# A change to a kernel

A Trainium2 kernel in Tile for eight cores. Each change is traced through the code before it is run; then its result is given, and at the end why.

## The inputs

From the reference program:

~~~python
D_MODEL = 1024
BATCH = 1
SEQ = 512
DEPTH = 2
CHUNK = 128
SGU_GROUPS = 8
SGU_WIDTH = D_MODEL
SGU_GROUP_DIM = SGU_WIDTH // SGU_GROUPS
SB_HEADS = 8
SB_HEAD_DIM = 128
SB_WIDTH = SB_HEADS * SB_HEAD_DIM
Q_BLOCK = 128
D_FF = 4 * D_MODEL
CONV_WIDTH = 3
N_MOD = 6
EPS = 1e-6
IN_COLS = 2 * SGU_WIDTH + 3 * SB_WIDTH + 2 * D_MODEL
kernel_name = "hybrid_sgu_stickbreaking_convffn_trunk"
_drawn_inputs = setup_float32
def setup_float32(seed: int = 0) -> dict:
    key = jax.random.key(0)
    ks = jax.random.split(key, 20)
    L, D = DEPTH, D_MODEL
    nrm = lambda k, shape, sc: jax.random.normal(k, shape, jnp.float32) * sc
    return {
        "x": nrm(ks[0], (BATCH, SEQ, D), 1.0),
        "c": nrm(ks[1], (BATCH, D), 1.0),
        "w_ada": nrm(ks[2], (L, D, N_MOD * D), 0.1 * D ** -0.5),
        "b_ada": nrm(ks[3], (L, N_MOD * D), 0.05),
        "g_pre_mix": 1.0 + nrm(ks[4], (L, D), 0.05),
        "g_post_mix": 1.0 + nrm(ks[5], (L, D), 0.05),
        "g_pre_ffn": 1.0 + nrm(ks[6], (L, D), 0.05),
        "g_post_ffn": 1.0 + nrm(ks[7], (L, D), 0.05),
        "w_in": nrm(ks[8], (L, D, IN_COLS), D ** -0.5),
        "g_sgu": 1.0 + nrm(ks[9], (L, SGU_WIDTH), 0.05),
        "w_spatial": nrm(ks[10], (L, SGU_GROUPS, CHUNK, CHUNK), CHUNK ** -0.5),
        "b_spatial": 1.0 + nrm(ks[11], (L, SGU_GROUPS, CHUNK), 0.1),
        "w_a_out": nrm(ks[12], (L, SGU_WIDTH, D), SGU_WIDTH ** -0.5),
        "w_b_out": nrm(ks[13], (L, SB_WIDTH, D), SB_WIDTH ** -0.5),
        "w_o": nrm(ks[14], (L, D, D), D ** -0.5),
        "w_up": nrm(ks[15], (L, D, 2 * D_FF), D ** -0.5),
        "conv_w": nrm(ks[16], (L, CONV_WIDTH, 2 * D_FF), CONV_WIDTH ** -0.5),
        "conv_b": nrm(ks[17], (L, 2 * D_FF), 0.02),
        "w_down": nrm(ks[18], (L, D_FF, D), D_FF ** -0.5),
    }
def setup_float32(seed=0):
    import zlib
    import numpy as np
    out = dict(_drawn_inputs(seed))
    spreads = {}
    factors = {}
    for name, (base, spread) in spreads.items():
        noise = np.random.default_rng([zlib.crc32(name.encode()), seed]).standard_normal(out[name].shape)
        drawn = base * np.exp(spread * noise) if base else spread * noise
        out[name] = __import__('jax').numpy.asarray(drawn.astype(out[name].dtype))
    for name, factor in factors.items():
        out[name] = (out[name] * factor).astype(out[name].dtype)
    return out
def setup_inputs():
    return {k: jnp.asarray(v).astype(jnp.bfloat16) for k, v in setup_float32(0).items()}
~~~

## The kernel

This version passes the check below.

~~~python
from contextlib import ExitStack
import numpy as np
import ml_dtypes
import concourse.bass as bass
from concourse import mybir
C3 = ("core_a", "core_b", "hbm")
AF = mybir.ActivationFunctionType
ALU = mybir.AluOpType
BF = mybir.dt.bfloat16
F32 = mybir.dt.float32
I32 = mybir.dt.int32
EPS = 1e-6
GROUPS = [list(range(8))]
NOSYNC = mybir.DependencyInfo(mybir.DependencyClass.NoSync, mybir.DependencyReason.DATA)
SYNC = mybir.DependencyInfo(mybir.DependencyClass.Sync, mybir.DependencyReason.DATA)
def input_shard_spec():
    return {
        "w_a_out": (None, None, C3),
        "w_b_out": (None, None, C3),
        "w_o": (None, C3, None),
        "w_down": (None, C3, None),
        "w_spatial": (None, C3, None, None),
        "b_spatial": (None, C3, None),
        "g_sgu": (None, C3),
    }
def _const_table():
    k = np.arange(128)[:, None]
    q = np.arange(128)[None, :]
    ident = (k == q).astype(np.float32)
    tri = -(k >= q).astype(np.float32)
    neg1 = -np.ones((128, 128), np.float32)
    mneg = np.where(q > k, 0.0, -30000.0).astype(np.float32)
    m01 = (q > k).astype(np.float32)
    lower = (q >= k).astype(np.float32)
    oned = np.full((128, 128), 1.0 / 1024, np.float32)
    s16 = (k % 16 == np.arange(16)[None, :]).astype(np.float32)
    t = np.concatenate([ident, tri, neg1, mneg, m01, lower, oned, s16], axis=1)
    return t.astype(ml_dtypes.bfloat16)
def kernel(tc, ins, outs):
    nc = tc.nc
    pid = nc.sync.partition_id()
    V, S, P, T = nc.vector, nc.scalar, nc.gpsimd, nc.tensor
    with (
        tc.sbuf_pool(name="wts", bufs=1) as wp,
        tc.sbuf_pool(name="xch", bufs=1) as xp,
        tc.sbuf_pool(name="wrk", bufs=2) as wk,
        tc.tile_pool(name="drm", bufs=1, space=bass.MemoryType.DRAM) as dp,
        tc.psum_pool(name="pmm", bufs=3) as pmm,
        tc.psum_pool(name="pat", bufs=3) as pat,
        tc.psum_pool(name="ppt", bufs=2) as ppt,
        tc.manual_schedule(),
        ExitStack() as everything,
    ):
        loads, depth, gate = [], [6], []
        def ld(out, in_):
            d = nc.sync.dma_start(out=out, in_=in_)
            if len(loads) >= depth[0]:
                tc.add_manual_dep(d.ins, loads[-depth[0]].ins.name, SYNC, reason="load depth")
            if gate:
                tc.add_manual_dep(d.ins, gate.pop().ins.name, SYNC, reason="load gate")
            loads.append(d)
            return d
        gathered = {n + str(l): xp.tile([128, 8, nt], F32, name=f"e_{n}{l}")
                    for l in range(2) for n, nt in (("a0", 2), ("a1", 4))}
        hmix, hffn, ufa, ata = ([xp.tile([128, 8, 256], BF, name=f"{n}{h}") for h in range(2)]
                                for n in ("hmix", "hffn", "ufa", "ata"))
        stall = [xp.tile([128, 8, 4], F32, name=f"sta{h}") for h in range(2)]
        rcm = [xp.tile([128, 2, 1024], BF, name=f"rcm{h}") for h in range(2)]
        oall = [dp.tile([8, 32, 1024], BF, name=f"oall{h}") for h in range(2)]
        landing = [*gathered.values(), *hmix, *hffn, *ufa, *ata, *stall, *rcm, *oall]
        cc = everything.enter_context(tc.collective(replica_groups=GROUPS, shared_outs=[t[:] for t in landing], sems=34))
        sems = iter(cc.sems)
        def exchange(out, in_, pattern, acquire, a2a=False):
            s = next(sems)
            inc = cc.remote_dma_broadcast_einops(out, in_, remote_sem=s, **{"rearrange" if a2a else "repeat": pattern})
            cc.wait_inc(s, inc, acquire=[acquire])
        ctab = nc.inline_tensor(_const_table(), name="ctab")
        cst = wp.tile([128, 128 * 7 + 16], BF, name="cst")
        crow = wp.tile([128, 8], BF, name="crow")
        ld(crow[:], ins["c"][0].rearrange("(p k) -> p k", k=8))
        ada0, ada1 = [None, None], [None, None]
        def load_ada0(l):
            ada0[l] = wp.tile([128, 8, 256], BF, name=f"ada0_{l}", tag="ada0")
            src = ins["w_ada"][l, :, 0:2048].rearrange("(p k) (r c) -> p k r c", k=8, r=8)
            ld(ada0[l][:], src[:, :, bass.ds(pid, 1), :].rearrange("p k r c -> p k (r c)"))
        def load_ada1(l):
            ada1[l] = wp.tile([128, 8, 512], BF, name=f"ada1_{l}", tag="ada1")
            src = ins["w_ada"][l, :, 2048:6144].rearrange("(p k) (r c) -> p k r c", k=8, r=8)
            for h in range(2):
                ld(ada1[l][:, 4 * h:4 * h + 4], src[:, 4 * h:4 * h + 4, bass.ds(pid, 1), :].rearrange("p k r c -> p k (r c)"))
        load_ada0(0)
        x0 = wp.tile([32, 2, 1024], BF, name="x0")
        ld(x0[:], ins["x"][0].rearrange("(h r t) d -> r t h d", h=2, r=8)[bass.ds(pid, 1)].rearrange("r t h d -> (r t) h d"))
        nc.scalar.dma_start(out=cst[:], in_=ctab[:, :])
        ident, tri, neg1, mneg, m01, lower, oned = (cst[:, 128 * i:128 * i + 128] for i in range(7))
        s16 = cst[:, 896:912]
        rows = wp.tile([64, 128], BF, name="rows")
        rows2 = wp.tile([128, 128], BF, name="rows2")
        cvr = wp.tile([16, 512], BF, name="cvr")
        wsp = wp.tile([128, 2, 128], BF, name="wsp")
        bsp = wp.tile([128, 2, 128], BF, name="bsp")
        nc.sync.dma_start(out=rows2[0:96, :], in_=ins["b_ada"].rearrange("l (k c) -> (l k) c", c=128))
        for v, nm, q in ((0, "g_pre_mix", nc.scalar), (1, "g_post_mix", nc.scalar), (2, "g_pre_ffn", nc.gpsimd), (3, "g_post_ffn", nc.gpsimd)):
            q.dma_start(out=rows[16 * v:16 * v + 16, :], in_=ins[nm].rearrange("l (k c) -> (l k) c", c=128))
        S.preload_act_table_set("gelu_and_others")
        kon = wp.tile([128, 33], F32, name="kon")
        V.memset(kon[:, 0:32], -0.5)
        V.memset(kon[:, 32:33], EPS)
        nc.gpsimd.dma_start(out=rows2[96:98, :], in_=ins["g_sgu"][:, :])
        nc.gpsimd.dma_start(out=wsp[:], in_=ins["w_spatial"][:, 0].rearrange("l t s -> t l s"))
        win = [wp.tile([128, 8, 7, 128], BF, name=f"win{l}", tag=f"win{l}") for l in range(2)]
        wao = [wp.tile([128, 8, 128], BF, name=f"wao{l}") for l in range(2)]
        wbo = [wp.tile([128, 8, 128], BF, name=f"wbo{l}") for l in range(2)]
        woo = [wp.tile([128, 1024], BF, name=f"woo{l}") for l in range(2)]
        wup = [wp.tile([128, 8, 2, 512], BF, name="wup0"), None]
        wdn = [wp.tile([128, 4, 1024], BF, name=f"wdn{l}") for l in range(2)]
        def load_win(l):
            v = ins["w_in"][l].rearrange("(k p) (s r c) -> p k s r c", p=128, s=7, r=8)
            for s in (1, 4, 0, 5, 6, 2, 3):
                ld(win[l][:, :, s], v[:, :, s, bass.ds(pid, 1), :].rearrange("p k r c -> p k (r c)"))
        def load_mix(l):
            ld(wao[l][:], ins["w_a_out"][l].rearrange("(k p) n -> p k n", p=128))
            ld(wbo[l][:], ins["w_b_out"][l].rearrange("(k p) n -> p k n", p=128))
            ld(woo[l][:], ins["w_o"][l])
        def load_ffn(l):
            if l == 1:
                wup[1] = wp.tile([128, 8, 2, 512], BF, name="wup1", tag="win0")
            v = ins["w_up"][l].rearrange("(k p) (s r c) -> p k s r c", p=128, s=2, r=8)
            for k in range(0, 8, 2):
                for s in range(2):
                    ld(wup[l][:, k:k + 2, s], v[:, k:k + 2, s, bass.ds(pid, 1), :].rearrange("p k r c -> p k (r c)"))
            for j in range(0, 4, 2):
                ld(wdn[l][:, j:j + 2], ins["w_down"][l].rearrange("(j p) n -> p j n", p=128)[:, j:j + 2])
        depth[0] = 2
        load_win(0)
        nc.sync.dma_start(out=bsp[:], in_=ins["b_spatial"].rearrange("l o t -> o l t").broadcast_to([128, 2, 128]))
        nc.sync.dma_start(out=cvr[0:12, :], in_=ins["conv_w"].rearrange("l kk (s r f) -> (l kk s) r f", s=2, r=8)[
            :, bass.ds(pid, 1)].rearrange("a r f -> a (r f)"))
        nc.sync.dma_start(out=cvr[12:16, :], in_=ins["conv_b"].rearrange("l (s r f) -> (l s) r f", s=2, r=8)[
            :, bass.ds(pid, 1)].rearrange("a r f -> a (r f)"))
        load_ada1(0)
        depth[0] = 3
        load_mix(0)
        load_ffn(0)
        rT = wp.tile([128, 64], F32, name="rT")
        rT2 = wp.tile([128, 98], F32, name="rT2")
        cvT = wp.tile([128, 16, 4], F32, name="cvT")
        wst = wp.tile([128, 2, 128], BF, name="wst")
        def small_first():
            pr2 = pmm.tile([128, 98], F32, name="pr2", tag="mm")
            T.matmul(pr2[:], rows2[0:98, :], cst[0:98, 0:98], start=True, stop=True)
            V.tensor_copy(rT2[:], pr2[:])
            pr = pmm.tile([128, 64], F32, name="pr", tag="mm")
            T.matmul(pr[:], rows[:], cst[0:64, 0:64], start=True, stop=True)
            V.tensor_copy(rT[:], pr[:])
        def small_wsp():
            pw = pmm.tile([128, 2, 128], F32, name="pw", tag="mm")
            for l in range(2):
                T.matmul(pw[:, l], wsp[:, l], ident, start=True, stop=True)
            V.tensor_tensor(wst[:], pw[:], lower.unsqueeze(1).broadcast_to([128, 2, 128]), ALU.mult)
        def small_conv():
            pc = pmm.tile([128, 4, 16], F32, name="pc", tag="mm")
            for j in range(4):
                T.matmul(pc[:, j], cvr[:, j * 128:j * 128 + 128], cst[0:16, 0:16], start=True, stop=True)
            V.tensor_copy(cvT[:], pc[:].rearrange("p j i -> p i j"))
        def gvec(v, l):
            return rT[:, (v * 2 + l) * 8:(v * 2 + l) * 8 + 8]
        def convw(l, kk):
            o = (l * 3 + kk) * 2
            return cvT[:, o:o + 2].rearrange("p s j -> p (s j)")
        def convb(l):
            return cvT[:, 12 + 2 * l:14 + 2 * l].rearrange("p s j -> p (s j)")
        cth = wp.tile([128, 8], F32, name="cth")
        S.activation(cth[:], crow[:], AF.Tanh, scale=0.5)
        csg = wp.tile([128, 8], F32, name="csg")
        V.tensor_scalar(csg[:], cth[:], 0.5, 0.5, ALU.mult, ALU.add)
        cact = wp.tile([128, 8], BF, name="cact")
        V.tensor_tensor(cact[:], csg[:], crow[:], ALU.mult)
        def ada_piece(w, nt, name):
            ps = pat.tile([128, nt], F32, name="ps_" + name, tag="at")
            for j in range(nt):
                for k in range(8):
                    T.matmul(ps[:, j:j + 1], w[:, k, j * 128:j * 128 + 128], cact[:, k:k + 1],
                             start=k == 0, stop=k == 7)
            mine = xp.tile([128, nt], F32, name="m_" + name)
            V.tensor_copy(mine[:], ps[:])
            every = gathered[name]
            exchange(every[:], mine[:], "R p j -> S p R j", every[:])
            return every[:].rearrange("p r j -> p (r j)")
        mixA, mixB, mixG, ffnA, ffnB, ffnG = ([None, None] for _ in range(6))
        def scale_of(l, raw, off, v, name):
            t0 = wp.tile([128, 8], F32, name=name + "0")
            t1 = wp.tile([128, 8], F32, name=name)
            V.scalar_tensor_tensor(t0[:], raw[0], 1.0, rT2[:, l * 48 + off:l * 48 + off + 8], ALU.add, ALU.add)
            V.tensor_tensor(t1[:], t0[:], gvec(v, l), ALU.mult)
            return t1
        def shift_of(l, raw, off, name):
            t1 = wp.tile([128, 8], F32, name=name)
            V.tensor_tensor(t1[:], raw[0], rT2[:, l * 48 + off:l * 48 + off + 8], ALU.add)
            return t1
        def ada_first(l, e=None):
            e = ada_piece(ada0[l], 2, f"a0{l}") if e is None else e
            mixB[l] = shift_of(l, [e[:, 0:8]], 0, f"mixB{l}")
            mixA[l] = scale_of(l, [e[:, 8:16]], 8, 0, f"mixA{l}")
        def ada_second(l):
            e = ada_piece(ada1[l], 4, f"a1{l}")
            mixG[l] = scale_of(l, [e[:, 0:8]], 16, 1, f"mixG{l}")
            ffnB[l] = shift_of(l, [e[:, 8:16]], 24, f"ffnB{l}")
            ffnA[l] = scale_of(l, [e[:, 16:24]], 32, 2, f"ffnA{l}")
            ffnG[l] = scale_of(l, [e[:, 24:32]], 40, 3, f"ffnG{l}")
        xT = [wp.tile([128, 8, 2, 16], F32, name=f"xT{h}") for h in range(2)]
        ada_first_start = ada_piece(ada0[0], 2, "a00")
        px = [pmm.tile([128, 8, 32], F32, name="px", tag="mm") for h in range(2)]
        for h in range(2):
            for k in range(8):
                T.matmul(px[h][:, k], x0[:, h, k * 128:k * 128 + 128], cst[0:32, 0:32], start=True, stop=True)
        def square(src):
            sq = wk.tile([128, 8, 32], BF, name="sq", tag="sq")
            S.activation(sq[:].rearrange("p k (c t) -> p k c t", c=2), src, AF.Square)
            return sq
        def rstd(sq):
            ps = ppt.tile([128, 32], F32, name="pms", tag="pt")
            for k in range(8):
                T.matmul(ps[:], oned, sq[:, k], start=k == 0, stop=k == 7)
            v = wk.tile([128, 32], F32, name="ms", tag="ms")
            S.activation(v[:], ps[:], AF.Identity, bias=kon[:, 32:33])
            r = wk.tile([128, 32], F32, name="rr", tag="rr")
            P.tensor_tensor(r[:], v[:], kon[:, 0:32], ALU.pow)
            return r
        def bk(vec):
            return vec[:].unsqueeze(2).broadcast_to([128, 8, 32])
        def bt(r):
            return r[:].unsqueeze(1).broadcast_to([128, 8, 32])
        def flat(t):
            return t[:].rearrange("p k c t -> p k (c t)")
        hsend = [xp.tile([128, 8, 32], BF, name=f"hs{h}") for h in range(2)]
        stin = [xp.tile([128, 4], F32, name=f"sti{h}") for h in range(2)]
        ufs = [xp.tile([128, 256], BF, name=f"ufs{h}") for h in range(2)]
        ats = [xp.tile([128, 256], BF, name=f"ats{h}") for h in range(2)]
        pts = [xp.tile([128, 2, 1024], BF, name=f"pts{h}") for h in range(2)]
        kT = [wp.tile([128, 512], BF, name=f"kT{l}") for l in range(2)]
        vb = [wp.tile([128, 4, 128], BF, name=f"vb{l}") for l in range(2)]
        halo = [wp.tile([128, 8, 2], F32, name=f"halo{l}") for l in range(2)]
        def section(w, h, out):
            for k in range(8):
                T.matmul(out, w(k), hmix[h][:, k], start=k == 0, stop=k == 7)
        table = [""]
        def use_table(name):
            if table[0] != name:
                table[0] = name
                if name == "nle":
                    S.preload_act_table_set("natural_log_exp_and_others")
        class Half:
            def __init__(self, l, h):
                self.l, self.h = l, h
            def ag(self, dst, src, pattern):
                out = dst[:].rearrange("p k (r t) -> p k r t", r=8) if "k" in pattern else dst[:]
                exchange(out, src[:], pattern, dst[:])
            def a2a(self, dst, src):
                exchange(dst[:], src[:], "R (S t) c f -> S (R t) c f", dst[:], a2a=True)
            def N0(self):
                h = self.h
                self.sq = square(px[h][:].rearrange("p k (t c) -> p k c t", c=2))
                V.tensor_copy(xT[h][:], px[h][:].rearrange("p k (t c) -> p k c t", c=2))
                r = rstd(self.sq)
                self.xa = wk.tile([128, 8, 32], F32, name="xa", tag="xa")
                V.tensor_tensor(self.xa[:], flat(xT[h]), bt(r), ALU.mult)
            def N00(self):
                self.times(bk(mixA[0]), mixB[0], hmix)
            def times(self, factor, B, dst):
                h, xa = self.h, self.xa
                V.tensor_tensor(xa[:], xa[:], factor, ALU.mult)
                V.tensor_tensor(hsend[h][:].rearrange("p k (t c) -> p k c t", c=2),
                                xa[:].rearrange("p k (c t) -> p k c t", c=2),
                                B[:].unsqueeze(2).unsqueeze(3).broadcast_to([128, 8, 2, 16]), ALU.add)
                self.ag(dst[h], hsend[h], "R p k t -> S p k R t")
            def N1(self):
                self.r = rstd(self.sq)
            def N2(self):
                self.times(bt(self.r), mixB[self.l], hmix)
            def Wv(self):
                l, h, W = self.l, self.h, win[self.l]
                use_table("gelu")
                vg = self.vg = wk.tile([128, 2, 128], F32, name="vg", tag="vg")
                jk = wk.tile([128, 128], BF, name="jk", tag="jk", bufs=1)
                for c in range(2):
                    pv = pmm.tile([128, 2, 128], F32, name="pv", tag="mm")
                    for k in range(8):
                        T.matmul(pv[:], hmix[h][:, k, c * 128:c * 128 + 128], W[:, k, 1:5:3], start=k == 0, stop=k == 7)
                    S.activation(vg[:, c], pv[:, 0], AF.Gelu, accum_out=stin[h][:, 2 * c:2 * c + 1])
                    V.tensor_copy(vb[l][:, 2 * h + c], pv[:, 1])
                    V.scalar_tensor_tensor(jk[:], vg[:, c], 1.0, vg[:, c], ALU.mult, ALU.mult,
                                           accum_out=stin[h][:, 2 * c + 1:2 * c + 2])
                self.ag(stall[h], stin[h], "R p f -> S p R f")
            def Wu(self):
                W, h = win[self.l], self.h
                use_table("gelu")
                pu = pmm.tile([128, 256], F32, name="pu", tag="mm")
                ug = self.ug = wk.tile([128, 256], BF, name="ug", tag="ug")
                section(lambda k: W[:, k, 0], h, pu[:])
                S.activation(ug[:], pu[:], AF.Gelu)
            def Wg(self):
                W, h = win[self.l], self.h
                use_table("gelu")
                pg = pmm.tile([128, 2, 256], F32, name="pg", tag="mm")
                th = self.th = wk.tile([128, 2, 256], F32, name="th", tag="th")
                for g in range(2):
                    section(lambda k: W[:, k, 5 + g], h, pg[:, g])
                S.activation(th[:], pg[:], AF.Tanh, scale=0.5)
            def Wqk(self):
                l, W, h = self.l, win[self.l], self.h
                pqk = pmm.tile([128, 2, 256], F32, name="pqk", tag="mm")
                qT = self.qT = wk.tile([128, 256], BF, name="qT", tag="qT")
                section(lambda k: W[:, k, 2], h, pqk[:, 0])
                section(lambda k: W[:, k, 3], h, pqk[:, 1])
                S.activation(qT[:], pqk[:, 0], AF.Copy, scale=128.0 ** -0.5)
                V.tensor_copy(kT[l][:, 256 * h:256 * h + 256], pqk[:, 1])
            def LN(self):
                l, h, vg = self.l, self.h, self.vg
                ss = wk.tile([128, 2, 2], F32, name="ss", tag="ss")
                V.tensor_reduce(ss[:].rearrange("p a b -> p (a b)"), stall[h][:].rearrange("p r f -> p f r"),
                                axis=mybir.AxisListType.X, op=ALU.add)
                mu = wk.tile([128, 2], F32, name="mu", tag="mu")
                V.tensor_scalar(mu[:], ss[:, :, 0], 1.0 / 1024, None, ALU.mult)
                m2 = wk.tile([128, 2], F32, name="m2", tag="m2")
                V.tensor_tensor(m2[:], mu[:], mu[:], ALU.mult)
                var = wk.tile([128, 2], F32, name="var", tag="var")
                V.scalar_tensor_tensor(var[:], ss[:, :, 1], 1.0 / 1024, m2[:], ALU.mult, ALU.subtract)
                V.tensor_scalar(var[:], var[:], EPS, EPS, ALU.add, ALU.max)
                rs = wk.tile([128, 2], F32, name="rs", tag="rs")
                P.tensor_tensor(rs[:], var[:], kon[:, 0:2], ALU.pow)
                vn = wk.tile([128, 2, 128], BF, name="vn", tag="vn")
                pf = pat.tile([128, 2, 128], F32, name="pf", tag="at")
                for c in range(2):
                    V.tensor_scalar(vn[:, c], vg[:, c], mu[:, c:c + 1], rs[:, c:c + 1], ALU.subtract, ALU.mult)
                    T.matmul(pf[:, c], vn[:, c], wst[:, l], start=True, stop=True)
                ff = wk.tile([128, 2, 128], BF, name="ff", tag="ff")
                V.scalar_tensor_tensor(ff[:], pf[:], rT2[:, 96 + l:97 + l],
                                       bsp[:, l].unsqueeze(1).broadcast_to([128, 2, 128]), ALU.mult, ALU.add)
                V.tensor_tensor(ufs[h][:], ff[:].rearrange("p a b -> p (a b)"), self.ug[:], ALU.mult)
                self.ag(ufa[h], ufs[h], "R p f -> S p R f")
            def Z1(self):
                l, h = self.l, self.h
                nb = self.nb = 2 * h + 2
                groups = self.groups = [[0, 1]] if h == 0 else [[0, 1], [2, 3]]
                qlo = self.qlo = {j: max(0, (j - 2 * h) * 128) for j in range(nb)}
                slot = self.slot = {}
                for gi, g in enumerate(groups):
                    off = 0
                    for j in g:
                        slot[j] = (gi, off, 256 - qlo[j])
                        off += 256 - qlo[j]
                self.pz, self.spl = {}, {}
                order = list(reversed(list(enumerate(groups))))
                for gi, g in order:
                    n = sum(slot[j][2] for j in g)
                    z = self.pz[gi] = pat.tile([128, n], F32, name=f"z{gi}", tag="at")
                    for j in g:
                        _, o, w = slot[j]
                        T.matmul(z[:, o:o + w], kT[l][:, j * 128:j * 128 + 128], self.qT[:, qlo[j]:256],
                                 start=j == g[0], stop=False, skip_group_check=True)
                self.order = order
            def Z1e(self):
                h, slot, order = self.h, self.slot, self.order
                use_table("nle")
                zcs = {}
                for gi, g in order:
                    n = sum(slot[j][2] for j in g)
                    zc = zcs[gi] = wk.tile([128, n], F32, name="zc", tag=f"zc{gi}")
                    V.tensor_scalar(zc[:], self.pz[gi][:], 30.0, None, ALU.min)
                    S.activation(zc[:], zc[:], AF.Exp)
                    S.activation(zc[:], zc[:], AF.Ln, bias=1.0)
                for gi, g in order:
                    n = sum(slot[j][2] for j in g)
                    sp = self.spl[gi] = wk.tile([128, n], BF, name="sp", tag=f"sp{gi}")
                    V.tensor_tensor(sp[:], zcs[gi][:], self.pz[gi][:], ALU.max)
                    for j in g:
                        if j >= 2 * h:
                            o = slot[j][1]
                            V.tensor_tensor(sp[:, o:o + 128], sp[:, o:o + 128], m01, ALU.mult)
            def Z2(self):
                h, nb, slot, qlo, spl = self.h, self.nb, self.slot, self.qlo, self.spl
                use_table("nle")
                self.att = {}
                for gi, g in reversed(list(enumerate(self.groups))):
                    n = sum(slot[j][2] for j in g)
                    z = self.pz[gi]
                    for j in reversed(g):
                        if j >= 2 * h:
                            o = slot[j][1]
                            T.matmul(z[:, o:o + 128], ident, mneg, start=False, stop=False, skip_group_check=True)
                    for j in reversed(g):
                        _, o, w = slot[j]
                        T.matmul(z[:, o:o + w], tri, spl[gi][:, o:o + w], start=False, stop=False, skip_group_check=True)
                        for j2 in range(j + 1, nb):
                            gi2, o2, w2 = slot[j2]
                            d = qlo[j2] - qlo[j]
                            T.matmul(z[:, o + d:o + w], neg1, spl[gi2][:, o2:o2 + w2],
                                     start=False, stop=j2 == nb - 1, skip_group_check=True)
                    at = self.att[gi] = wk.tile([128, n], BF, name="at", tag=f"at{gi}")
                    S.activation(at[:], z[:], AF.Exp)
            def Z3(self):
                l, h, nb, slot, qlo = self.l, self.h, self.nb, self.slot, self.qlo
                pav = pat.tile([128, 256], F32, name="pav", tag="at")
                for j in range(nb):
                    gi, o, w = slot[j]
                    T.matmul(pav[:, qlo[j]:256], vb[l][:, j], self.att[gi][:, o:o + w],
                             start=j == 0, stop=j == nb - 1, skip_group_check=True)
                S.activation(ats[h][:], pav[:], AF.Copy)
                self.ag(ata[h], ats[h], "R p f -> S p R f")
            def Y(self):
                l, h, th = self.l, self.h, self.th
                py = pmm.tile([128, 2, 256], F32, name="py", tag="mm")
                for r in range(8):
                    T.matmul(py[:, 0], wao[l][:, r], ufa[h][:, r], start=r == 0, stop=r == 7)
                V.scalar_tensor_tensor(th[:, 0], th[:, 0], 1.0, py[:, 0], ALU.add, ALU.mult)
                for r in range(8):
                    T.matmul(py[:, 1], wbo[l][:, r], ata[h][:, r], start=r == 0, stop=r == 7)
                V.scalar_tensor_tensor(th[:, 1], th[:, 1], 1.0, py[:, 1], ALU.add, ALU.mult)
                mg = self.mg = wk.tile([128, 256], BF, name="mg", tag="mg")
                V.tensor_tensor(mg[:], th[:, 0], th[:, 1], ALU.add)
            def partials(self, mms, scale, dst):
                h = self.h
                for c in range(2):
                    for n in range(2):
                        pp = ppt.tile([128, 512], F32, name="pp", tag="pt")
                        last = mms(pp, c, n)
                        if c == 0 and n == 0:
                            self.first_pp = last
                        o = pts[h][:, c, n * 512:n * 512 + 512]
                        if n == 0:
                            S.activation(o, pp[:], AF.Copy, scale=scale)
                        else:
                            V.tensor_scalar(o, pp[:], scale, None, ALU.mult)
                self.a2a(dst[h], pts[h])
            def WO(self):
                mgv = self.mg[:].rearrange("p (i c) -> p c i", c=2)
                self.partials(lambda pp, c, n: T.matmul(pp[:], mgv[:, c], woo[self.l][:, n * 512:n * 512 + 512], start=True, stop=True),
                              0.5, rcm)
            def R0(self, recv, G):
                yp = ppt.tile([128, 8, 2, 16], F32, name="yp", tag="pt")
                for k in range(8):
                    for c in range(2):
                        T.matmul(yp[:, k, c], recv[:, c, k * 128:k * 128 + 128], s16, start=True, stop=True)
                self.sqy = square(yp[:])
                yg = self.yg = wk.tile([128, 8, 32], F32, name="yg", tag="yg")
                V.tensor_tensor(yg[:], flat(yp), bk(G), ALU.mult)
            def R1p(self):
                self.r = rstd(self.sqy)
            def R1d(self, A):
                h, yg = self.h, self.yg
                V.tensor_tensor(yg[:], yg[:], bt(self.r), ALU.mult)
                V.tensor_tensor(flat(xT[h]), flat(xT[h]), yg[:], ALU.add)
                if A is not None:
                    sq = square(xT[h][:])
                    xa = wk.tile([128, 8, 32], F32, name="xa", tag="xa")
                    P.tensor_tensor(xa[:], flat(xT[h]), bk(A), ALU.mult)
                    return sq, xa
            def M0(self):
                self.R0(rcm[self.h], mixG[self.l])
            def M1p(self):
                self.R1p()
            def M1d(self):
                self.sq, self.xa = self.R1d(ffnA[self.l])
            def M2p(self):
                self.r = rstd(self.sq)
            def M2d(self):
                self.times(bt(self.r), ffnB[self.l], hffn)
            def corr0(self):
                l = self.l
                corr = self.corr = wk.tile([128, 8, 2], F32, name="corr", tag="corr")
                cw = wk.tile([128, 8], F32, name="cw", tag="cw")
                V.tensor_tensor(corr[:, :, 1], convw(l, 0), halo[l][:, :, 1], ALU.mult)
                V.tensor_tensor(cw[:], convw(l, 1), halo[l][:, :, 1], ALU.mult)
                V.tensor_tensor(corr[:, :, 0], convw(l, 0), halo[l][:, :, 0], ALU.mult)
                V.tensor_tensor(corr[:, :, 0], corr[:, :, 0], cw[:], ALU.add)
            def up(self, j, s):
                l, h = self.l, self.h
                i = s * 4 + j
                for k in range(8):
                    T.matmul(self.pu[:, s], wup[l][:, k, s, j * 128:j * 128 + 128], hffn[h][:, k], start=k == 0, stop=k == 7)
                return i, convw(l, 0)[:, i:i + 1], convw(l, 1)[:, i:i + 1], convw(l, 2)[:, i:i + 1], convb(l)[:, i:i + 1]
            def seam(self, i, y, u):
                if self.h == 0:
                    V.tensor_copy(halo[self.l][:, i], u[:, 254:256])
                else:
                    V.tensor_tensor(y[:, 0:2], y[:, 0:2], self.corr[:, i], ALU.add)
            def Ua(self, j):
                use_table("apx")
                if j == 0:
                    self.act = wk.tile([128, 4, 256], BF, name="act", tag="act")
                    if self.h == 1:
                        self.corr0()
                self.pu = pmm.tile([128, 2, 256], F32, name="pup", tag="mm")
                i, w0, w1, w2, wb = self.up(j, 0)
                u = self.pu[:, 0]
                y = self.y0 = wk.tile([128, 256], F32, name="cy0", tag="cy0")
                S.activation(y[:], u, AF.Identity, bias=wb, scale=w2)
                V.scalar_tensor_tensor(y[:, 1:256], u[:, 0:255], w1, y[:, 1:256], ALU.mult, ALU.add)
                V.scalar_tensor_tensor(y[:, 2:256], u[:, 0:254], w0, y[:, 2:256], ALU.mult, ALU.add)
                self.seam(i, y, u)
            def Ub(self, j):
                use_table("apx")
                i, w0, w1, w2, wb = self.up(j, 1)
                u = self.pu[:, 1]
                y = wk.tile([128, 256], F32, name="cy1", tag="cy1")
                t1 = wk.tile([128, 256], F32, name="ct1", tag="ct1")
                ga = wk.tile([128, 256], BF, name="ga", tag="ga")
                S.activation(y[:], u, AF.Identity, bias=wb, scale=w2)
                S.activation(t1[:, 1:256], u[:, 0:255], AF.Copy, scale=w1)
                S.activation(ga[:], self.y0[:], AF.Gelu_apprx_tanh)
                V.scalar_tensor_tensor(y[:, 2:256], u[:, 0:254], w0, y[:, 2:256], ALU.mult, ALU.add)
                self.seam(i, y, u)
                P.tensor_tensor(y[:, 1:256], y[:, 1:256], t1[:, 1:256], ALU.add)
                self.y1, self.ga, self.j = y, ga, j
            def Um(self):
                V.tensor_tensor(self.act[:, self.j], self.ga[:], self.y1[:], ALU.mult)
            def D(self):
                av = self.act[:].rearrange("p j (i c) -> p j c i", c=2)
                def mms(pp, c, n):
                    for j in range(4):
                        m = T.matmul(pp[:], av[:, j, c], wdn[self.l][:, j, n * 512:n * 512 + 512], start=j == 0, stop=j == 3)
                    return m
                self.partials(mms, 1.0, rcm)
            def F0(self):
                self.R0(rcm[self.h], ffnG[self.l])
            def F1p(self):
                self.R1p()
            def F1d(self):
                out = self.R1d(None if self.l == 1 else mixA[1])
                if out is not None:
                    nxt = a2 if self.h == 0 else b2
                    nxt.sq, nxt.xa = out
            def O(self):
                h = self.h
                xo = wk.tile([128, 8, 32], BF, name="xo", tag="xo")
                V.tensor_copy(xo[:].rearrange("p k (t c) -> p k c t", c=2), xT[h][:])
                orow = xp.tile([32, 1024], BF, name=f"orow{h}")
                for n in range(2):
                    po = pmm.tile([32, 512], F32, name="po", tag="mm")
                    for k in range(4):
                        T.matmul(po[:, k * 128:k * 128 + 128], xo[:, n * 4 + k], ident, start=True, stop=True)
                    if n == 0:
                        S.activation(orow[:, 0:512], po[:], AF.Copy)
                    else:
                        V.tensor_copy(orow[:, 512:1024], po[:])
                exchange(oall[h][:], orow[:], "R t f -> S R t f", oall[h][:])
                nc.sync.dma_start(out=outs[0][0, 256 * h:256 * h + 256, :].rearrange("(r t) f -> r t f", r=8), in_=oall[h][:])
        a, b = Half(0, 0), Half(0, 1)
        a2, b2 = Half(1, 0), Half(1, 1)
        def step(half, name):
            if name[0] == "U" and name[-1].isdigit():
                if name[1] in "ab":
                    getattr(half, name[:2])(int(name[2]))
                else:
                    half.Ua(int(name[1]))
                    half.Ub(int(name[1]))
            else:
                getattr(half, name)()
        def run(steps, la, lb):
            for st in steps.split():
                who, name = st.split(".")
                if who in "ab":
                    step(la if who == "a" else lb, name)
                elif who in "AB":
                    step(a2 if who == "A" else b2, name)
                else:
                    extra[name]()
        def loads1():
            gate.append(a.first_pp)
            load_ada0(1)
            load_ada1(1)
            load_win(1)
            load_mix(1)
        extra = {
            "ada0f": lambda: (small_first(), ada_first(0, ada_first_start)),
            "wsp": small_wsp,
            "ada0s": lambda: ada_second(0),
            "conv": small_conv,
            "loads1": loads1,
            "ffn1": lambda: load_ffn(1),
            "ada1f": lambda: ada_first(1),
            "ada1s": lambda: ada_second(1),
        }
        run("a.N0 b.N0 x.ada0f a.N00 b.N00 x.wsp a.Wv b.Wv a.Wu b.Wu a.Wg a.LN b.Wg b.LN a.Wqk a.Z1 a.Z1e b.Wqk b.Z1 a.Z2 b.Z1e a.Z3 "
            "x.ada0s x.conv b.Z2 a.Y b.Z3 a.WO b.Y x.loads1 a.M0 a.M1p b.WO a.M1d x.ffn1 a.M2p a.M2d "
            "b.M0 b.M1p a.Ua0 a.Ub0 b.M1d a.Um a.Ua1 b.M2p a.Ub1 b.M2d a.Um a.U2 a.Um a.U3 a.Um x.ada1f x.ada1s b.Ua0 a.D b.Ub0 b.Um b.U1 b.Um "
            "a.F0 a.F1p b.Ua2 a.F1d b.Ub2 b.Um A.N1 b.Ua3 A.N2 b.Ub3 b.Um b.D", a, b)
        run("A.Wv A.Wu b.F0 b.F1p A.Wg b.F1d B.N1 A.Wqk A.LN A.Z1 A.Z1e B.N2 A.Z2 A.Z3 B.Wv B.Wu B.Wg A.Y B.Wqk A.WO B.LN B.Z1 B.Z1e A.M0 A.M1p "
            "B.Z2 A.M1d B.Z3 A.M2p A.M2d B.Y B.WO "
            "A.Ua0 A.Ub0 A.Um B.M0 B.M1p A.U1 B.M1d A.Um A.Ua2 B.M2p A.Ub2 B.M2d A.Um A.U3 A.Um B.Ua0 A.D B.Ub0 B.Um B.U1 B.Um "
            "A.F0 A.F1p B.U2 A.F1d B.Um A.O B.U3 B.Um B.D B.F0 B.F1p B.F1d B.O", a, b)
~~~

## The check

Each version is built for the chip and then run in the instruction-level simulator with its race detector on. The run must end, and the outputs must be finite and agree with the reference within bounds. A version can fail by a data race, a semaphore race, a deadlock, NaN or inf, wrong values, a read of memory that it has not written, or a refusal by the build. The simulator fills memory that was never written with NaN and refuses most reads of bytes that still belong to an earlier tile. Tile gives a tile its slot at its first write; tiles of one tag take their slots in the order in which the code first writes them, while other ready work may be reordered; a deadlock over slots is found when the kernel is built.

## Change 1, to the kernel above

~~~diff
--- before.py
+++ after.py
@@ -214,6 +214,18 @@
         for h in range(2):
             for k in range(8):
                 T.matmul(px[h][:, k], x0[:, h, k * 128:k * 128 + 128], cst[0:32, 0:32], start=True, stop=True)
+        def rsqrt(E, v, n, tag):
+            y = wk.tile([128, n], F32, name="ry" + tag, tag="ry" + tag)
+            a = wk.tile([128, n], F32, name="ra" + tag, tag="ra" + tag)
+            q = wk.tile([128, n], F32, name="rq" + tag, tag="rq" + tag)
+            k3 = (5 / 16) ** (1 / 3)
+            E.tensor_scalar(y[:].bitcast(I32), v[:].bitcast(I32), -0.5, float(0x5F3759DF), ALU.mult, ALU.add)
+            E.scalar_tensor_tensor(a[:], y[:], -k3, y[:], ALU.mult, ALU.mult)
+            E.tensor_tensor(a[:], a[:], v[:], ALU.mult)
+            E.scalar_tensor_tensor(q[:], a[:], 21 / 16 / k3 ** 2, a[:], ALU.add, ALU.mult)
+            E.scalar_tensor_tensor(q[:], q[:], 35 / 16 / k3, a[:], ALU.add, ALU.mult)
+            E.scalar_tensor_tensor(y[:], q[:], 35 / 16, y[:], ALU.add, ALU.mult)
+            return y
         def square(src):
             sq = wk.tile([128, 8, 32], BF, name="sq", tag="sq")
             S.activation(sq[:].rearrange("p k (c t) -> p k c t", c=2), src, AF.Square)
@@ -224,9 +236,7 @@
                 T.matmul(ps[:], oned, sq[:, k], start=k == 0, stop=k == 7)
             v = wk.tile([128, 32], F32, name="ms", tag="ms")
             S.activation(v[:], ps[:], AF.Identity, bias=kon[:, 32:33])
-            r = wk.tile([128, 32], F32, name="rr", tag="rr")
-            P.tensor_tensor(r[:], v[:], kon[:, 0:32], ALU.pow)
-            return r
+            return rsqrt(P, v, 32, "n")
         def bk(vec):
             return vec[:].unsqueeze(2).broadcast_to([128, 8, 32])
         def bt(r):
@@ -582,8 +592,8 @@
             "ada1f": lambda: ada_first(1),
             "ada1s": lambda: ada_second(1),
         }
-        run("a.N0 b.N0 x.ada0f a.N00 b.N00 x.wsp a.Wv b.Wv a.Wu b.Wu a.Wg a.LN b.Wg b.LN a.Wqk a.Z1 a.Z1e b.Wqk b.Z1 a.Z2 b.Z1e a.Z3 "
-            "x.ada0s x.conv b.Z2 a.Y b.Z3 a.WO b.Y x.loads1 a.M0 a.M1p b.WO a.M1d x.ffn1 a.M2p a.M2d "
+        run("a.N0 b.N0 x.ada0f a.N00 b.N00 x.wsp a.Wv b.Wv a.Wu b.Wu a.Wg a.LN b.Wg b.LN a.Wqk a.Z1 a.Z1e b.Wqk b.Z1 x.conv a.Z2 x.ada0s b.Z1e a.Z3 "
+            "b.Z2 a.Y b.Z3 a.WO b.Y x.loads1 a.M0 a.M1p b.WO a.M1d x.ffn1 a.M2p a.M2d "
             "b.M0 b.M1p a.Ua0 a.Ub0 b.M1d a.Um a.Ua1 b.M2p a.Ub1 b.M2d a.Um a.U2 a.Um a.U3 a.Um x.ada1f x.ada1s b.Ua0 a.D b.Ub0 b.Um b.U1 b.Um "
             "a.F0 a.F1p b.Ua2 a.F1d b.Ub2 b.Um A.N1 b.Ua3 A.N2 b.Ub3 b.Um b.D", a, b)
         run("A.Wv A.Wu b.F0 b.F1p A.Wg b.F1d B.N1 A.Wqk A.LN A.Z1 A.Z1e B.N2 A.Z2 A.Z3 B.Wv B.Wu B.Wg A.Y B.Wqk A.WO B.LN B.Z1 B.Z1e A.M0 A.M1p "
~~~

### Trace

1. The hunks, in order.
 - Hunk 1 adds `rsqrt(E, v, n, tag)`. It uses three `wk` tiles (tags "ryn", "ran", "rqn", two slots each, [128,32] F32), an int32 view of `y` and `v`, and six instructions on engine `E`.
 - Hunk 2 has `rstd` return `rsqrt(P, v, 32, "n")`. It drops tag "rr" and the `P.tensor_tensor(... ALU.pow)` that read `kon[:, 0:32]`.
 - Hunk 3 moves `x.conv` from after a.Z3 to between b.Z1 and a.Z2, and `x.ada0s` from after a.Z3 to between a.Z2 and b.Z1e. This touches pool `pmm` tag "mm", pool `pat` tag "at", and the order in which `next(sems)` is taken.

2. Arithmetic of `rsqrt`. Does the polynomial give the inverse square root?
 Let t = y²v. Then a = -k3·t, with k3³ = 5/16. The next line is q = (a + 21/16/k3²)·a = a² + (21/16/k3²)a. After the following line, q = (q + 35/16/k3)·a = a³ + (21/16/k3²)a² + (35/16/k3)a.
 Substituting gives -5/16·t³ + 21/16·t² - 35/16·t. The last line adds 35/16 and multiplies by y.
 With e = 1 - t, the series 1 + e/2 + 3e²/8 + 5e³/16 has constant 2.1875 = 35/16, t coefficient -(0.5 + 0.75 + 0.9375) = -35/16, t² coefficient 0.375 + 0.9375 = 21/16 and t³ coefficient -5/16. All four agree, signs included.
 The usual seed is within about 3.5 percent, so |e| is about 0.07 and the remainder 35/128·e⁴ is about 7e-6.

3. The seed line: `E.tensor_scalar(y[:].bitcast(I32), v[:].bitcast(I32), -0.5, float(0x5F3759DF), ALU.mult, ALU.add)`. Does float arithmetic on integers spoil it?
 The Trainium skill's GPSIMD page says that the ordinary elementwise path computes in fp32. For v = 1 the int is 0x3F800000 = 1065353216, exact in fp32. Half of it is 532676608, and 1597463007 - 532676608 is about 1064786399, below 2^31.
 Near 2^30 the fp32 spacing is 64 to 128, so rounding moves y by roughly 1e-5 relative at most. The cubic correction absorbs that, since e changes by only 2e-5. Truncation or rounding on conversion back to int32 is smaller still.
 The input is positive: `v` is a mean of squares plus `kon[:, 32:33]` = EPS. No NaN seed arises.

4. Legality on the engine. `v`, `y`, `a` and `q` are SBUF tiles; the PSUM tile `ps` is read only by `S.activation(v[:], ps[:], ...)`. So the rule that GpSimd cannot touch PSUM is kept.
 Four-byte views on four-byte tiles keep alignment. All shapes are [128,32].
 Does GpSimd take `scalar_tensor_tensor`? The kernel uses that builder only on `V` elsewhere. The Trainium skill does not say whether GpSimd has it or refuses it. No printed line refuses it, so a build refusal remains a residual risk rather than a finding.

5. Writers before readers inside `rsqrt`. `y` is written by the seed, `a` from `y`, then `a` in place with `v`, then `q` from `a`, `q` in place with `a`, and `y` in place with `q`. Every tile is fully written before its first read, and each in-place operand covers the same elements as its output.
 These run back to back on Pool. The skill warns that consecutive Pool instructions are no barrier between Q7 cores, which bites a read of partitions another core wrote. Here every operand keeps its partition, so core k reads only its own 16. Tile also tracks the dependencies.

6. Lifetimes of the returned tile. "rr" had two slots and lived from `rstd` to its last reader (`N0`, `times`, `R1d`). "ryn" has two slots and the same readers.
 First trip: a.N0 takes slot 0 and its multiply `V.tensor_tensor(self.xa[:], ...)` ends it; b.N0 takes slot 1. A middle trip: b.M1p, a.Ua0, a.Ub0, b.M1d hold one tile; a.M2d read its own before b.M1p. In the second layer, "A.F1p B.U2 A.F1d" again holds one. "ran" and "rqn" die inside the call. "ms" now lives until the `a*v` multiply, still inside the call. No third live tile appears.

7. Space. Growth is 3·2·128 - 2·128 = 512 bytes per partition.
 Rough total before: `wp` about 105,100 (win0's slot raised to 16,384 by wup1), `xp` about 57,000, `wk` about 44,100, so near 206,200. The usable space is about 208 KiB, roughly 212,800. The margin of about 6.6 KB, before small padding, holds 512 more bytes.

8. `x.conv` earlier: `T.matmul(pc[:, j], cvr[...], cst[0:16, 0:16])`. Is `cvr` loaded, and is a "mm" slot free?
 Both `cvr` DMAs are issued right after load_win(0), and none of the loads up to them carries a gate on compute (`gate` is filled only in loads1). PE may wait there but the DMA ends. The a.Wqk and b.Wqk tiles are released by the qT and kT copies, which precede and do not need conv. `pc` is emptied by `V.tensor_copy(cvT[:], ...)`. First read of `cvT` is in Ua or corr0, much later.

9. `x.ada0s` earlier: "at" has three slots. After b.Z1 the live tiles are a.z0, b.z1 and b.z0, so all three are full. Does `ps_a10` wait for something later?
 a.z0's last reader is `S.activation(at[:], z[:], AF.Exp)` in a.Z2, now ahead of ada0s. Thus ps_a10 takes that slot. It is emptied by `V.tensor_copy(mine[:], ps[:])`, whose nearest earlier V work is a.Z1e, the kT copy and conv's copy. Then `pav` of a.Z3 takes the slot.
 Must slots rotate, sending pav to b.z1's slot before b.Z2? In the old order pav then ps_a10 were both written before b.Z2; a strict ring would have put ps_a10 on b.z1's slot and closed a cycle. Slots come from a free pool, so the new order needs only the one recycled slot.

10. The exchange inside ada0s. V now waits for `gathered["a10"]` before b.Z1e. Does any core's send depend on that wait?
 The send needs only `mine`, from ada1_0, loaded without a gate, and cact. Every core runs the same list and sends before it consumes, so no cycle forms.
 `next(sems)` hands a different semaphore to a1 and to a's ata, identically on all cores. The count stays 4 ada + 28 in halves + 2 outputs = 34. Each semaphore is used once, and each landing tile has its own wait and acquire.
 mixG and its companions read `rT`, `rT2`, written in ada0f; M0 reads mixG later.

11. Neighbouring state. `ada_piece` and `small_conv` issue no activation, so `use_table` is undisturbed. Their matmuls open tiles in their own PSUM banks, so the open accumulation in b.z1 and b.z0 keeps its bits.

12. Weighing. No fault is established. The riskiest new access is ps_a10 taking a slot with both b score tiles live; the a.Z2 line `S.activation(at[:], z[:], AF.Exp)` frees one first. What remains is the unstated support of `scalar_tensor_tensor` and the int32 view on GpSimd. The forecast is a pass, with a build refusal as the main alternative.

Verdict before the run: it passes the check (chance of passing: 73 in 100).

### Result

The version was refused by the build.

~~~text
ValueError: I-285: Engine Pool is invalid for TensorScalarPtr instruction. Must be DVE. A scalar_tensor_tensor runs only on the Vector engine (DVE), and the compiler refuses the program. Use nc.vector.scalar_tensor_tensor
~~~

## Trying a fix

I-285 says that a TensorScalarPtr instruction made by `scalar_tensor_tensor` is invalid on Pool and must run on DVE. Step 4 left this open as a residual risk. `rsqrt` calls `E.scalar_tensor_tensor` four times, and the changed line `return rsqrt(P, v, 32, "n")` binds `E` to `nc.gpsimd`; the message does not say which of the four was refused, likely the first. Every other printed call of that builder is already on `V`. A repair that keeps these calls must put all four on the Vector engine. Passing `V` does so at the only call site, keeps the polynomial, and avoids Pool handoffs within the chain, which splitting off only those four lines would add. The pow in `LN` is a permitted Pool `tensor_tensor` and stays.

~~~diff
--- before.py
+++ after.py
@@ -237,5 +237,5 @@
             v = wk.tile([128, 32], F32, name="ms", tag="ms")
             S.activation(v[:], ps[:], AF.Identity, bias=kon[:, 32:33])
-            return rsqrt(P, v, 32, "n")
+            return rsqrt(V, v, 32, "n")
         def bk(vec):
             return vec[:].unsqueeze(2).broadcast_to([128, 8, 32])
~~~

All six `rsqrt` instructions now go to Vector, so the four refused ones are legal. Shapes, tags and the 512 added bytes stay as before. The new waits on `v` depend only on earlier matmuls and activations, so no cycle arises. The refusal may still hide a fault in the int32 seed or in the earlier `x.ada0s`, whose slot is freed by a.Z2. A pass is likely. Chance of passing: 86 in 100.

The patched version passed the check.

The run confirms that the chain on Vector builds and passes, with the new orders of `x.conv` and `x.ada0s` kept; it was not run on a chip. The patch cures the fault. It gives up the Pool placement of the chain, and so its possible overlap with Vector work. Whether Pool takes the `E.tensor_scalar` seed line was not tested alone. No other printed line needs mending.

## Why change 1 failed

The rule that decides the case comes from the build's message: a `scalar_tensor_tensor` belongs on the Vector engine, whatever its shapes and memories. Before the change `rstd` gave Pool one `P.tensor_tensor` with `ALU.pow`, and the kernel's other Pool compute instructions were also `tensor_tensor`, with `ALU.pow`, `ALU.mult` or `ALU.add`.

On a chip. The build refuses this version, so no program exists and nothing reaches a chip.

The trace in hindsight. Step 4 went wrong. It asked "Does GpSimd take `scalar_tensor_tensor`?", noted that "The kernel uses that builder only on `V` elsewhere", and then closed with "No printed line refuses it, so a build refusal remains a residual risk rather than a finding." The absence of a printed refusal was taken as leave, and step 12 forecast a pass.

The printed code gave a strong sign though no proof. Every earlier `scalar_tensor_tensor` is on `V`, while `P` carries only `tensor_tensor` as compute; four new instructions per call were therefore of a kind this kernel had never given Pool, and the `E.tensor_scalar` seed line was another. That should have outweighed the sound arithmetic of steps 2 and 3.

Step 7 gave its totals without the addition, but they hold: the printed tiles before the change sum to about 105,100 bytes per partition in `wp`, 57,040 in `xp` and 44,064 in `wk`, before padding. The patched version keeps the polynomial, its three tiles and the new run order, and it passed. That bears out steps 2 and 7 for the check, step 3 only with the seed line on Vector, and the conclusions of steps 8 to 10 that the earlier `x.conv` and `x.ada0s` bring no fault.

To carry over. When a change hands a helper another engine, check each instruction kind in it for that engine; in this build `scalar_tensor_tensor` is accepted on Vector only, so a helper that contains it cannot take `nc.gpsimd`.
